# A change to a kernel

A Trainium2 kernel in Tile. Each change is traced through the code before it is run; then its result is given, and at the end why.

## The inputs

From the reference program:

~~~python
D_MODEL = 1024
BATCH = 1
SEQ = 2048
DEPTH = 2
N_A_LAYERS = DEPTH // 2
N_B_LAYERS = DEPTH - N_A_LAYERS
LRU_WIDTH = D_MODEL * 3 // 2
LRU_BLOCKS = 16
LRU_BLOCK_W = LRU_WIDTH // LRU_BLOCKS
CONV_WIDTH = 4
LRU_C = 8.0
N_Q_HEADS = 16
N_KV_HEADS = 2
GROUP = N_Q_HEADS // N_KV_HEADS
HEAD_DIM = 64
ATT_WIDTH = N_Q_HEADS * HEAD_DIM
WINDOW = 128
BLOCK = 128
EPS = 1e-6
kernel_name = "yoco_rglru_swa_sink_alibi_trunk"
_drawn_inputs = setup_inputs
def setup_inputs(seed: int = 0) -> dict:
    key = jax.random.key(seed)
    ks = jax.random.split(key, 20)
    nA, nB, R, D = N_A_LAYERS, N_B_LAYERS, LRU_WIDTH, D_MODEL
    f32 = jnp.float32
    nrm = lambda k, shape, s: jax.random.normal(k, shape, f32) * s
    x = jax.random.normal(ks[0], (BATCH, SEQ, D), f32)
    a_norm_g = 1.0 + nrm(ks[1], (nA, D), 0.02)
    a_w_in = nrm(ks[2], (nA, D, 2 * R), D ** -0.5)
    a_conv_w = nrm(ks[3], (nA, CONV_WIDTH, R), CONV_WIDTH ** -0.5)
    a_conv_b = nrm(ks[4], (nA, R), 0.01)
    a_gate_r_w = nrm(ks[5], (nA, LRU_BLOCKS, LRU_BLOCK_W, LRU_BLOCK_W), LRU_BLOCK_W ** -0.5)
    a_gate_r_b = nrm(ks[6], (nA, R), 0.01)
    a_gate_i_w = nrm(ks[7], (nA, LRU_BLOCKS, LRU_BLOCK_W, LRU_BLOCK_W), LRU_BLOCK_W ** -0.5)
    a_gate_i_b = nrm(ks[8], (nA, R), 0.01)
    a8 = jax.random.uniform(ks[9], (nA, R), f32, 0.9, 0.999)
    a0 = a8 ** (1.0 / LRU_C)
    a_lambda = jnp.log(a0) - jnp.log1p(-a0)
    a_w_out = nrm(ks[10], (nA, R, D), R ** -0.5)
    kv_norm_g = 1.0 + nrm(ks[11], (D,), 0.02)
    w_kv = nrm(ks[12], (D, 2 * N_KV_HEADS * HEAD_DIM), D ** -0.5)
    k_norm_g = 1.0 + nrm(ks[13], (HEAD_DIM,), 0.02)
    b_norm_g = 1.0 + nrm(ks[14], (nB, D), 0.02)
    b_w_in = nrm(ks[15], (nB, D, 2 * ATT_WIDTH), D ** -0.5)
    q_norm_g = 1.0 + nrm(ks[16], (nB, HEAD_DIM), 0.02)
    sinks = nrm(ks[17], (nB, N_Q_HEADS), 0.5)
    b_w_out = nrm(ks[18], (nB, ATT_WIDTH, D), ATT_WIDTH ** -0.5)
    return {"x": x, "a_norm_g": a_norm_g, "a_w_in": a_w_in, "a_conv_w": a_conv_w,
            "a_conv_b": a_conv_b, "a_gate_r_w": a_gate_r_w, "a_gate_r_b": a_gate_r_b,
            "a_gate_i_w": a_gate_i_w, "a_gate_i_b": a_gate_i_b, "a_lambda": a_lambda,
            "a_w_out": a_w_out, "kv_norm_g": kv_norm_g, "w_kv": w_kv, "k_norm_g": k_norm_g,
            "b_norm_g": b_norm_g, "b_w_in": b_w_in, "q_norm_g": q_norm_g, "sinks": sinks,
            "b_w_out": b_w_out}
def setup_inputs(seed=0):
    import zlib
    import numpy as np
    out = dict(_drawn_inputs(seed))
    spreads = {}
    factors = {'a_norm_g': 5.232,
     'a_gate_r_b': 8.0,
     'a_gate_i_b': 8.0,
     'kv_norm_g': 8.0,
     'k_norm_g': 8.0,
     'b_norm_g': 8.0,
     'q_norm_g': 8.0,
     'sinks': 64.0}
    for name, (base, spread) in spreads.items():
        noise = np.random.default_rng([zlib.crc32(name.encode()), seed]).standard_normal(out[name].shape)
        drawn = base * np.exp(spread * noise) if base else spread * noise
        out[name] = __import__('jax').numpy.asarray(drawn.astype(out[name].dtype))
    for name, factor in factors.items():
        out[name] = (out[name] * factor).astype(out[name].dtype)
    return out
~~~

## The kernel

This version passes the check below. Parts that the changes do not touch are left out, as marked.

~~~python
import itertools
import math
from contextlib import ExitStack
import numpy as np
import concourse.bass as bass
import concourse.tile as tile
from concourse import mybir
from concourse.masks import make_identity
from concourse._compat import with_exitstack
F32 = mybir.dt.float32
F16 = mybir.dt.float16
BF16 = mybir.dt.bfloat16
I32 = mybir.dt.int32
U32 = mybir.dt.uint32
AF = mybir.ActivationFunctionType
ALU = mybir.AluOpType
AX = mybir.AxisListType
P = 128
S = 2048
D = 1024
R = 1536
NB = S // P
KD = D // P
KR = R // P
CH = 512
NCH = S // CH
NTRI = 4
HEADS = 16
HD = 64
EPS = 1e-6
GCOLS = 576
NEG = -3.0e38
GAP_QK, GAP_SOFT, GAP_PT, NORM_AT, SPLIT_AT = 700.0, 8000.0, 9500.0, 0, 5
RATE = (3, 2, 2, 2)
LN2_15 = 15.0 * math.log(2.0)
DEBUG = ()
@with_exitstack
def trunk(ctx, tc, x, wA, gw, par, gains, woA, wkv, wB, woB, vec, alib, out, dbg=None):
    nc = tc.nc
    dbg = dbg or {}
    act, dve, pool, pe = nc.scalar, nc.vector, nc.gpsimd, nc.tensor
    cp = ctx.enter_context(tc.tile_pool(name="cp", bufs=1))
    wp = ctx.enter_context(tc.tile_pool(name="wp", bufs=1))
    xpool = ExitStack()
    xp = xpool.enter_context(tc.tile_pool(name="xn", bufs=1))
    tmp = [xp]
    dr = ctx.enter_context(tc.tile_pool(name="dr", bufs=1, space=bass.MemoryType.DRAM))
    psA = ExitStack()
    tpb = [2]
    psum = [psA.enter_context(tc.tile_pool(name="psA", bufs=1, space=bass.MemoryType.PSUM))]
    id16 = xp.tile([P, P], F16, name="id16")
    make_identity(nc, id16)
    id32 = xp.tile([P, P], F32, name="id32")
    make_identity(nc, id32)
    ones = cp.tile([P, P], F32, name="ones")
    dve.memset(ones, 1.0)
    mhalf = cp.tile([P, HEADS], F32, name="mhalf")
    dve.memset(mhalf, -0.5)
    gain = xp.tile([P, 3 * KD], F32, name="gain")
    nc.sync.dma_start(gain, gains)
    gabs = xp.tile([P, 3 * KD], F32, name="gabs")
    dve.scalar_tensor_tensor(gabs, gain, -1.0, gain, ALU.mult, ALU.max)
    pr = xp.tile([P, KR, 8], F32, name="pr")
    nc.sync.dma_start(pr, par.rearrange("p (t c) -> p t c", c=8))
    yD = dr.tile([NB, P, KR, P], F32, name="yD")
    x1D = dr.tile([NB, P, D], F32, name="x1D")
    def pst(shape, dt, tag, name, bufs):
        return psum[0].tile(shape, dt, tag=tag, name=name, bufs=bufs)
    cnt = [0]
    def uniq(s):
        cnt[0] += 1
        return f"{s}_{cnt[0]}"
    def floor2(mx, n, keep):
        tp = pst([n, P], F32, "tp", uniq("f2t"), 2)
        pe.transpose(tp, mx, id32)
        m1 = xp.tile([n, 1], F32, tag="f2m", name=uniq("f2m"), bufs=2)
        dve.tensor_reduce(m1, tp, AX.X, ALU.max)
        m2 = xp.tile([n, 1], F32, tag="f2n", name=uniq("f2n"), bufs=2)
        dve.tensor_scalar(m2, m1, 1e-30, None, ALU.max)
        m3 = xp.tile([n, 1], F32, tag="f2o", name=uniq("f2o"), bufs=2)
        dve.tensor_scalar(m3.bitcast(U32), m2.bitcast(U32), 0x7F800000, None, ALU.bitwise_and)
        dg = xp.tile([n, n], F32, tag="f2d", name=uniq("f2d"), bufs=2)
# ... lines 83 to 86 left out
    def col(name, n=1):
        return tmp[0].tile([P, n], F32, tag=f"{name}{n}", name=uniq(name), bufs=2)
    def mm(o, lhsT, rhs, start, stop):
        pe.matmul(o, lhsT, rhs, start=start, stop=stop, skip_group_check=True)
    cb2 = xp.tile([P, 2], F32, name="cb2")
    cneg = xp.tile([P, KR], F32, name="cneg")
    chalf = xp.tile([P, KR], F32, name="chalf")
    def conv_bounds():
        cabs = xp.tile([P, KR, 5], F32, name="cabs")
        dve.scalar_tensor_tensor(cabs, pr[:, :, 0:5], -1.0, pr[:, :, 0:5], ALU.mult, ALU.max)
        csum = xp.tile([P, KR], F32, name="csum")
        dve.tensor_reduce(csum, cabs[:, :, 0:4], AX.X, ALU.add)
        cmx = xp.tile([P, 2], F32, name="cmx")
        dve.tensor_reduce(cmx[:, 0:1], csum, AX.X, ALU.max)
        dve.tensor_reduce(cmx[:, 1:2], cabs[:, :, 4], AX.X, ALU.max)
        floor2(cmx, 2, cb2)
    def decay():
        nlam = xp.tile([P, KR], F32, name="nlam")
        lamv = pr[:, :, 7]
        dve.tensor_scalar(nlam, lamv, -1.0, None, ALU.mult)
        nal = xp.tile([P, KR], F32, name="nal")
        dve.tensor_tensor(nal, nlam, lamv, ALU.min)
        ee = xp.tile([P, KR], F32, name="ee")
        act.activation(ee, nal, AF.Exp)
        e2 = xp.tile([P, KR], F32, name="e2")
        dve.tensor_scalar(e2, ee, 2.0, None, ALU.add)
        e3 = xp.tile([P, KR], F32, name="e3")
        dve.reciprocal(e3, e2)
        sv = xp.tile([P, KR], F32, name="sv")
        dve.tensor_tensor(sv, ee, e3, ALU.mult)
        s2 = xp.tile([P, KR], F32, name="s2")
        dve.tensor_tensor(s2, sv, sv, ALU.mult)
        hn = xp.tile([P, KR], F32, name="hn")
        dve.tensor_scalar(hn, s2, 1.0 / 17.0, 1.0 / 15.0, ALU.mult, ALU.add)
        for d in (13, 11, 9, 7, 5, 3, 1):
            dve.tensor_tensor(hn, hn, s2, ALU.mult)
            dve.tensor_scalar(hn, hn, 1.0 / d, None, ALU.add)
        dve.tensor_tensor(hn, hn, sv, ALU.mult)
        sp = xp.tile([P, KR], F32, name="sp")
        dve.tensor_scalar(sp, nlam, 0.0, None, ALU.max)
        dve.scalar_tensor_tensor(sp, hn, 2.0, sp, ALU.mult, ALU.add)
        dve.tensor_scalar(cneg, sp, -8.0, None, ALU.mult)
        dve.tensor_scalar(chalf, sp, 4.0, None, ALU.mult)
    def wtile(name):
        return wp.tile([P, 2, 3072], F16, tag="W", name=name, bufs=4)
    def absmax_rows(src, nk, gcol, dest):
        a = col("amx", nk)
        dve.tensor_reduce(a, src, AX.X, ALU.max, apply_absolute_value=True)
        dve.tensor_tensor(a, a, gabs[:, gcol : gcol + nk], ALU.mult)
        dve.tensor_reduce(dest, a, AX.X, ALU.max)
    def row_scales(nk, gcol, inv):
        gs = col("gs", nk)
        dve.tensor_scalar(gs, gain[:, gcol : gcol + nk], inv, 16384.0, ALU.mult, ALU.mult)
        return gs
    def split_flat(src, scale, hi, lo):
        act.activation(hi, src, AF.Copy, scale=scale)
        dve.scalar_tensor_tensor(lo, src, scale, hi, ALU.mult, ALU.subtract)
    def rstd10(ss):
        var = col("var")
        dve.tensor_scalar(var, ss, 1.0 / D, EPS, ALU.mult, ALU.add)
        rs = col("rs")
        pool.tensor_tensor(rs, var, mhalf[:, 0:1], ALU.pow)
        r10 = col("r10")
        dve.tensor_scalar(r10, rs, 1024.0, None, ALU.mult)
        return r10
    def normalize(xb, hi, lo):
        ss = col("ss")
        act.activation(lo.bitcast(BF16), xb, AF.Square, accum_out=ss)
        split_flat(xb, rstd10(ss), hi, lo)
    def transpose_to(parts, dest):
        for w in range(2):
            tp = pst([P, KD, P], F16, "tp", uniq("xt"), tpb[0])
            for k in range(KD):
                pe.transpose(tp[:, k], parts[w][:, k * P : (k + 1) * P], id16)
            if w == 0:
                act.copy(dest[:, w], tp)
            else:
                dve.tensor_copy(dest[:, w], tp)
    def flip(src, dest):
        nc.sync.dma_start_transpose(dest, src)
    def run_side(side, n):
        for _ in range(n):
            if next(side, None) is None:
                return
    def drain(g):
        for _ in g or ():
            pass
    PASSES = ((0, 0), (0, 1), (1, 0))
    p1pool = ExitStack()
    p1 = p1pool.enter_context(tc.tile_pool(name="p1", bufs=1, side="right"))
    ymx = xp.tile([P, NCH, KR], F32, name="ymx")
    xnT = [xp.tile([P, 2 * KD * CH], F16, name=f"xnT{c}") for c in range(NCH)]
    xnV = [t.rearrange("p (w k n) -> p w k n", w=2, k=KD) for t in xnT]
    uhist = xp.tile([P, KR, 3], F32, name="uhist")
    hlast = xp.tile([P, KR], F32, name="hlast")
    def stx(name, shape, dt=F32):
        return p1.tile(shape, dt, tag="st", name=uniq(name), bufs=3)
    def load_x(c, b, dst):
        nc.sync.dma_start(dst, x[c * CH + b * P : c * CH + (b + 1) * P, :])
    def turn_x(c, b, parts):
        transpose_to(parts, xnV[c][:, :, :, b * P : (b + 1) * P])
    def xparts(i):
        if i % 2 == 0:
            t = p1.tile([P, 2, D], F16, tag="xhl", name=uniq("xhl"), bufs=1)
            return t[:, 0], t[:, 1]
        return tuple(p1.tile([P, D], F16, tag=f"ri{w}", name=uniq("xri"), bufs=4) for w in range(2))
    def norm_chunk(c):
        for b in range(CH // P):
            xb = stx("xb", [P, D])
            load_x(c, b, xb)
            yield 1
            t = p1.tile([P, 2, D], F16, tag="xhl", name=uniq("xhl"), bufs=1)
            normalize(xb, t[:, 0], t[:, 1])
            flip(t.rearrange("p w d -> p (w d)"), xnV[c].rearrange("p w k n -> p (w k) n")[:, :, b * P : (b + 1) * P])
            yield 1
    def prep_part(g, part, W):
        st = []
        for h in range(2):
            t = stx("st", [P, 4, 384])
            c0 = part * R + g * 384
            nc.sync.dma_start(
                t, wA[:, c0 : c0 + 384].rearrange("(k p) c -> p k c", p=P)[:, 4 * h : 4 * h + 4]
            )
            st.append(t)
        yield 1
        mx = col("mx", 2)
        for h in range(2):
            absmax_rows(st[h], 4, 4 * h, mx[:, h : h + 1])
            yield 1
        m = col("m")
        dve.tensor_reduce(m, mx, AX.X, ALU.max)
        pw = col("pw%d" % part)
        floor2(m, 1, pw)
        inv = col("inv")
        dve.reciprocal(inv, pw)
        gs = row_scales(KD, 0, inv)
        w = wtile(uniq("w")).rearrange("p a (k c) -> p a k c", k=KD)
        W["w%d" % part], W["p%d" % part] = w, pw
        for k in range(KD):
            split_flat(st[k // 4][:, k % 4], gs[:, k : k + 1], w[:, 0, k], w[:, 1, k])
            if k % 2:
                yield 1
    def prep_gates(g, W):
        st = stx("gst", [P, 2 * GCOLS])
        nc.sync.dma_start(st, gw[g])
        yield 1
        m = col("m")
        dve.tensor_reduce(m, st, AX.X, ALU.max, apply_absolute_value=True)
        yield 1
        pw = col("pwg")
        floor2(m, 1, pw)
        inv = col("inv")
        dve.reciprocal(inv, pw)
        sc = col("gsc")
        dve.tensor_scalar(sc, inv, 16384.0, None, ALU.mult)
        w = p1.tile([P, 2, 2, GCOLS], F16, tag="gw", name=uniq("gw"), bufs=2)
        for i in range(2):
            split_flat(st[:, i * GCOLS : (i + 1) * GCOLS], sc, w[:, 0, i], w[:, 1, i])
            yield 1
        W["gt"], W["pg"] = w, pw
    def scales_x(g, W):
        px = W["p0"]
        b1 = col("b1")
        dve.tensor_scalar(b1, px, cb2[:, 0:1], 4096.0, ALU.mult, ALU.mult)
        b2 = col("b2")
        dve.scalar_tensor_tensor(b2, cb2[:, 1:2], 2.0, b1, ALU.mult, ALU.add)
        pb = col("pb")
        dve.tensor_scalar(pb.bitcast(U32), b2.bitcast(U32), 0x7F800000, None, ALU.bitwise_and)
        ipb = col("ipb")
        dve.reciprocal(ipb, pb)
        cws = col("cws")
        dve.tensor_scalar(cws, ipb, px, 1.0 / 1024.0, ALU.mult, ALU.mult)
        cbs = col("cbs")
        dve.tensor_scalar(cbs, ipb, 16384.0, None, ALU.mult)
        cw = xp.tile([P, 3, 5], F32, tag="cwS", name=uniq("cwS"), bufs=2)
        dve.tensor_scalar(cw[:, :, 0:4], pr[:, 3 * g : 3 * g + 3, 0:4], cws, None, ALU.mult)
        dve.tensor_scalar(cw[:, :, 4:5], pr[:, 3 * g : 3 * g + 3, 4:5], cbs, None, ALU.mult)
        isig = col("isig")
        dve.tensor_scalar(isig, pb, 2.0**-14, None, ALU.mult)
        W["cw"], W["isig"], W["pb"] = cw, isig, pb
    def scales_g(W):
        rsc = col("rsc")
        dve.tensor_scalar(rsc, W["pb"], W["pg"], 2.0**-28, ALU.mult, ALU.mult)
        gsc = col("gsc2")
        dve.tensor_scalar(gsc, W["p1"], 2.0**-24, None, ALU.mult)
        W["rsc"], W["gsc"] = rsc, gsc
    def prep(g, W):
        yield from prep_part(g, 0, W)
        scales_x(g, W)
        yield from prep_part(g, 1, W)
        yield from prep_gates(g, W)
        scales_g(W)
    def proj(w, j, c, name):
        o = pst([P, CH], F32, "mm", name, 6)
        n = 0
        for wi, xi in PASSES:
            for k in range(KD):
                mm(o, w[:, wi, k, j * P : (j + 1) * P], xnV[c][:, xi, k, :], n == 0, n == 3 * KD - 1)
                n += 1
        return o
    def unit(g, c, W, last=False):
        xs, hls, gss = [], [], []
        def inx(j):
            t = 3 * g + j
            o = proj(W["w0"], j, c, uniq("pu"))
            u = p1.tile([P, CH + 3], F32, tag="u", name=uniq("u"), bufs=3)
            act.copy(u[:, 3:], o)
            if c == 0:
                pool.memset(u[:, 0:3], 0.0)
            else:
                pool.tensor_copy(u[:, 0:3], uhist[:, t])
            if c + 1 < NCH:
                pool.tensor_copy(uhist[:, t], u[:, CH : CH + 3])
            xc = p1.tile([P, CH], F32, tag="xc", name=uniq("xc"), bufs=4)
            cw = W["cw"]
            dve.tensor_scalar(xc, u[:, 0:CH], cw[:, j, 0:1], cw[:, j, 4:5], ALU.mult, ALU.add)
            for d in range(1, 4):
                dve.scalar_tensor_tensor(xc, u[:, d : d + CH], cw[:, j, d : d + 1], xc, ALU.mult, ALU.add)
            hl = p1.tile([P, 2, CH], F16, tag="hl", name=uniq("hl"), bufs=4)
            act.copy(hl[:, 0], xc)
            dve.tensor_tensor(hl[:, 1], xc, hl[:, 0], ALU.subtract)
            xs.append(xc)
            hls.append(hl)
        def ing(j):
            o = proj(W["w1"], j, c, uniq("pg"))
            gs = p1.tile([P, CH], F32, tag="gs", name=uniq("gs"), bufs=4)
            act.activation(gs, o, AF.Sigmoid, scale=W["gsc"])
            dve.scalar_tensor_tensor(gs, o, W["gsc"], gs, ALU.mult, ALU.mult)
            gss.append(gs)
        def gate(w):
            gt = W["gt"]
            o = [pst([P, CH], F32, "mm", uniq("pr"), 6) for _ in range(3)]
            for j in range(3):
                for n, (wi, xi) in enumerate(PASSES):
                    mm(o[j], gt[:, wi, w, j * P : (j + 1) * P], hls[j][:, xi], n == 0, False)
            for n, (wi, xi) in enumerate(PASSES):
                mm(o[0][96:128], gt[:, wi, w, 384:416], hls[1][:, xi], False, n == 2)
                mm(o[1][0:64], gt[:, wi, w, 416:480], hls[0][:, xi], False, n == 2)
            for n, (wi, xi) in enumerate(PASSES):
                mm(o[1][64:128], gt[:, wi, w, 480:544], hls[2][:, xi], False, n == 2)
                mm(o[2][0:32], gt[:, wi, w, 544:576], hls[1][:, xi], False, n == 2)
            row = []
            for j in range(3):
                t = 3 * g + j
                v = p1.tile([P, CH], F32, tag=f"ri{w}", name=uniq("ri"), bufs=4)
                act.activation(v, o[j], AF.Sigmoid, bias=pr[:, t, 5 + w : 6 + w], scale=W["rsc"])
                row.append(v)
            return row
        def decayed(ra):
            qs = []
            for j in range(3):
                t = 3 * g + j
                q = p1.tile([P, CH], F32, tag="q", name=uniq("q"), bufs=3)
                act.activation(q, ra[j], AF.Tanh, scale=chalf[:, t : t + 1])
                qs.append(q)
            for j in range(3):
                t = 3 * g + j
                act.activation(ra[j], ra[j], AF.Exp, scale=cneg[:, t : t + 1])
            for j in range(3):
                act.activation(qs[j], qs[j], AF.Sqrt)
            return qs
        def recur(j, a, i, q):
            t = 3 * g + j
            dve.scalar_tensor_tensor(i, xs[j], W["isig"], i, ALU.mult, ALU.mult)
            dve.scalar_tensor_tensor(q, a, 1.0, q, ALU.add, ALU.mult)
            dve.tensor_tensor(i, i, q, ALU.mult)
            h = p1.tile([P, CH], F32, tag="h", name=uniq("h"), bufs=2)
            init = 0.0 if c == 0 else hlast[:, t : t + 1]
            dve.tensor_tensor_scan(h, a, i, init, ALU.mult, ALU.add)
            if c + 1 < NCH:
                pool.tensor_copy(hlast[:, t : t + 1], h[:, CH - 1 : CH])
            return h
        def emit_y(j, h):
            t = 3 * g + j
            gs = gss[j]
            dve.tensor_tensor(gs, h, gs, ALU.mult)
            dve.tensor_reduce(ymx[:, c, t : t + 1], gs, AX.X, ALU.max, apply_absolute_value=True)
            pool.dma_start(
                yD[4 * c : 4 * c + 4, :, t, :].rearrange("b p n -> p b n"),
                gs.rearrange("p (b n) -> p b n", n=P),
            )
        for j in range(3):
            inx(j)
            yield 1
        if not last:
            for j in range(3):
                ing(j)
# ... lines 374 to 377 left out
            for j in range(3):
                emit_y(j, recur(j, r[j], i[j], q[j]))
        else:
            ing(0)
            yield 1
# ... lines 383 to 392 left out
    part0 = prep_part(0, 0, W0)
    xs2 = [wtile(f"xs{i}").rearrange("p a c -> p (a c)").bitcast(F32) for i in range(2)]
    xb0 = [xs2[b // 3][:, (b % 3) * D : (b % 3 + 1) * D] for b in range(6)]
    load_x(0, 0, xb0[0])
    load_x(0, 1, xb0[1])
    next(part0)
    load_x(0, 2, xb0[2])
    load_x(0, 3, xb0[3])
    parts = {}
    for b in range(4):
        parts[b] = xparts(b)
        normalize(xb0[b], *parts[b])
        if b > 0:
            turn_x(0, b - 1, parts[b - 1])
        if b < 2:
            next(part0)
        if b == 1:
            next(part0)
    turn_x(0, 3, parts[3])
    drain(part0)
    conv_bounds()
    scales_x(0, W0)
    def first_side():
        yield from prep_part(0, 1, W0)
        yield from prep_gates(0, W0)
        decay()
        scales_g(W0)
    def side0():
        for c in range(1, NCH):
            yield from norm_chunk(c)
            yield "chunk"
    def w_out_scale():
        omx = xp.tile([P, KR], F32, name="omx")
        for k in range(KR):
            st = stx("wst", [P, D])
            nc.sync.dma_start(st, woA[k * P : (k + 1) * P, :])
            yield 1
            dve.tensor_reduce(omx[:, k : k + 1], st, AX.X, ALU.max, apply_absolute_value=True)
        om = col("m")
        dve.tensor_reduce(om, omx, AX.X, ALU.max)
        yield 1
        floor2(om, 1, pwo)
        iwo = xp.tile([P, 1], F32, name="iwo")
        dve.reciprocal(iwo, pwo)
        dve.tensor_scalar(swo, iwo, 16384.0, None, ALU.mult)
    wo = []
    def w_out_prep(q):
        w = wtile(uniq("wo")).rearrange("p a (k c) -> p a k c", k=3)
        wo.append(w)
        for k in range(3):
            st = stx("wst", [P, D])
            nc.sync.dma_start(st, woA[(3 * q + k) * P : (3 * q + k + 1) * P, :])
            yield 1
            split_flat(st, swo, w[:, 0, k], w[:, 1, k])
    def y_scale(c):
        ym = col("m")
        dve.tensor_reduce(ym, ymx[:, c], AX.X, ALU.max)
        floor2(ym, 1, py[c])
        iy = col("iy")
        dve.reciprocal(iy, py[c])
        dve.tensor_scalar(sy[c], iy, 16384.0, None, ALU.mult)
        dve.tensor_scalar(cA[c], py[c], pwo, 2.0**-28, ALU.mult, ALU.mult)
    pwo = xp.tile([P, 1], F32, name="pwo")
    swo = xp.tile([P, 1], F32, name="swo")
    py, sy, cA = ([xp.tile([P, 1], F32, name=f"{n}{c}") for c in range(NCH)] for n in ("py", "sy", "cA"))
    W = W0
    for g in range(NTRI):
        Wn = {}
        if g == 0:
            side = itertools.chain(first_side(), side0())
        elif g + 1 < NTRI:
            side = prep(g + 1, Wn)
        else:
            side = itertools.chain(w_out_scale(), w_out_prep(0), w_out_prep(1))
        for c in range(NCH):
            last = g == NTRI - 1 and c == NCH - 1
            if last:
                drain(side)
                side = w_out_prep(2)
            if g == 0 and c == NCH - 1:
                side = prep(1, Wn)
            for _ in unit(g, c, W, last):
                run_side(side, RATE[g] if not (g == 0 and c == 0) else 5)
            if g == 0 and c + 1 < NCH:
                while next(side, "chunk") != "chunk":
                    pass
            if g == NTRI - 1 and not last and c > 0:
                y_scale(c - 1)
        drain(side)
        W = Wn
    y_scale(NCH - 2)
    drain(w_out_prep(3))
    y_scale(NCH - 1)
    p1pool.close()
    bw = ctx.enter_context(tc.tile_pool(name="bw", bufs=1, side="right", reuse_waits="tile"))
    wq = [bw.tile([P, 2, 2, 2 * D], F16, name=f"wq{i}") for i in range(4)]
    wk = bw.tile([P, 2, KD, 256], F16, name="wk")
    vecs = bw.tile([P, 144], F32, name="vecs")
    xT = [bw.tile([P, 2 * KD, P], F16, name=f"xT{i}") for i in range(2)]
    nc.sync.dma_start(vecs, vec)
    pB = {k: bw.tile([P, 1], F32, name=f"pw_{k}") for k in ("kv", "q", "g", "o")}
    swb = bw.tile([P, 1], F32, name="swb")
    def out_block(b):
        c = b // 4
        base = xnT[b % 3].bitcast(F32)
        yb = base[:, 0 : KR * P]
        nc.sync.dma_start(yb, yD[b].rearrange("p t n -> p (t n)"))
        xb = base[:, KR * P : KR * P + D]
        nc.sync.dma_start(xb, x[b * P : (b + 1) * P, :])
        h0 = 2 * (KR * P + D)
        yh = [xnT[b % 3][:, h0 + i * KR * P : h0 + (i + 1) * KR * P] for i in range(2)]
        split_flat(yb, sy[c], *yh)
        o = [pst([P, CH], F32, "mm", uniq("po"), 6) for _ in range(2)]
        for lo, hi in ((0, 9), (9, KR)):
            for n in range(2):
                i = 0
                for t in range(lo, hi):
                    for yi, wi in PASSES:
                        mm(
                            o[n],
                            yh[yi][:, t * P : (t + 1) * P],
                            wo[t // 3][:, wi, t % 3, n * CH : (n + 1) * CH],
                            t == 0 and yi == 0 and wi == 0,
                            t == KR - 1 and wi == 1,
                        )
                yield 1
        for n in range(2):
            xs_ = xb[:, n * CH : (n + 1) * CH]
            dve.scalar_tensor_tensor(xs_, o[n], cA[c], xs_, ALU.mult, ALU.add)
        pool.dma_start(x1D[b], xb)
    stg = [0]
    def bstage(n):
        stg[0] += 1
        return xnT[3].bitcast(F32)[:, (stg[0] % 2) * 2048 : (stg[0] % 2) * 2048 + n]
    def prep_rows(load, pieces, nk, gcol, key):
        mx = col("bmx", pieces)
# ... lines 529 to 547 left out
    def load_kv(i):
        st = bstage(KD * 256).rearrange("p (k c) -> p k c", k=KD)
        nc.sync.dma_start(st, wkv.rearrange("(k p) c -> p k c", p=P))
        return st, wk[:, 0], wk[:, 1]
    def load_wB(half):
        def f(i):
            st = bstage(2 * D).rearrange("p (k c) -> p k c", k=2)
            nc.sync.dma_start(
                st, wB[2 * i * P : (2 * i + 2) * P, half * D : (half + 1) * D].rearrange("(k p) c -> p k c", p=P)
            )
            v = wq[i][:, :, :, half * D : (half + 1) * D]
            return st, v[:, 0], v[:, 1]
        return f
    def w_outB_scale():
        omb = col("omb", 4)
        for i in range(4):
            st = bstage(2 * D)
            nc.sync.dma_start(
                st.rearrange("p (k c) -> p k c", k=2),
                woB[2 * i * P : (2 * i + 2) * P, :].rearrange("(k p) c -> p k c", p=P),
            )
            yield 1
            dve.tensor_reduce(omb[:, i : i + 1], st, AX.X, ALU.max, apply_absolute_value=True)
        m = col("m")
        dve.tensor_reduce(m, omb, AX.X, ALU.max)
        yield 1
        floor2(m, 1, pB["o"])
        iwb = col("inv")
        dve.reciprocal(iwb, pB["o"])
        dve.tensor_scalar(swb, iwb, 16384.0, None, ALU.mult)
    side = itertools.chain(
        prep_rows(load_kv, 1, KD, KD, "kv"),
        prep_rows(load_wB(0), 4, 2, 2 * KD, "q"),
        prep_rows(load_wB(1), 4, 2, 2 * KD, "g"),
        w_outB_scale(),
    )
    for b in range(NB):
        for _ in out_block(b):
            run_side(side, 2 if b else 0)
        if b == NB - 3:
            drain(side)
            fx = xnT[3].bitcast(F32)[:, 0:D]
            nc.sync.dma_start(fx, x1D[0])
            fh = xnT[3][:, 2 * D : 4 * D]
            normalize(fx, fh[:, 0:D], fh[:, D : 2 * D])
            flip(fh, xT[0])
    xpool.close()
    psA.close()
    psum[0] = ctx.enter_context(tc.tile_pool(name="psB", bufs=1, space=bass.MemoryType.PSUM, reuse_waits="tile"))
    p3 = ctx.enter_context(tc.tile_pool(name="p3", bufs=1, reuse_waits="tile"))
    tmp[0] = p3
    wob = [wtile(uniq("wob")).rearrange("p a b -> p (a b)") for _ in range(3)]
    yhl = wob[2][:, 4 * D : 6 * D]
    ppx = wtile("ppx").rearrange("p a b -> p (a b)")
    xhl = ppx[:, 0 : 2 * D]
    pT = ppx[:, 2 * D : 4 * D].rearrange("p (w h n) -> p w h n", w=2, h=8)
    pU = ppx[:, 4 * D : 6 * D].rearrange("p (w h n) -> p w h n", w=2, h=8)
    def orow(wi, k):
        i = 3 * wi + k % 3 if k < 6 else 2 * wi + k - 6
        return wob[k // 3][:, i * D : (i + 1) * D]
    def prep_out(k):
        stw = p3.tile([P, D], F32, tag="f4", name=uniq("wst"), bufs=2)
        nc.sync.dma_start(stw, woB[k * P : (k + 1) * P, :])
        split_flat(stw, swb, orow(0, k), orow(1, k))
    gg = p3.tile([P, HD], F32, name="gg")
    dve.scalar_tensor_tensor(gg, vecs[:, 0:64], 0.125, vecs[:, 64:128], ALU.mult, ALU.mult)
    ggm = p3.tile([P, 1], F32, name="ggm")
    dve.tensor_reduce(ggm, gg, AX.X, ALU.max, apply_absolute_value=True)
    dve.tensor_scalar(ggm, ggm, 2.0**-20, None, ALU.max)
    pgg = p3.tile([P, 1], F32, name="pgg")
    dve.tensor_scalar(pgg.bitcast(U32), ggm.bitcast(U32), 0x7F800000, None, ALU.bitwise_and)
    igg = p3.tile([P, 1], F32, name="igg")
    dve.reciprocal(igg, pgg)
    gk = p3.tile([P, HD], F32, name="gk")
    dve.tensor_scalar(gk, gg, igg, 2048.0, ALU.mult, ALU.mult)
    qsc = p3.tile([P, HEADS], F32, name="qsc")
    ssc = p3.tile([P, HEADS], F32, name="ssc")
# ... lines 625 to 628 left out
    iss = p3.tile([P, 1], F32, name="iss")
    dve.tensor_scalar(iss, igg, 2.0**15, None, ALU.mult)
    al = p3.tile([P, 2 * P], F32, name="al")
    nc.sync.dma_start(al, alib)
    dve.tensor_scalar(al, al, iss, None, ALU.mult)
    negt = p3.tile([P, P], F32, name="negt")
    pool.affine_select(negt, ones, [[1, P]], ALU.is_gt, 0.0, base=0, channel_multiplier=-1)
    mask = p3.tile([P, P], I32, name="mask")
    dve.tensor_copy(mask, negt)
    dve.tensor_scalar(negt, negt, NEG, None, ALU.mult)
    def eps_of(key, name):
        i = p3.tile([P, 1], F32, name=name + "i")
        dve.reciprocal(i, pB[key])
        e = p3.tile([P, 1], F32, name=name)
        dve.tensor_scalar(i, i, 2.0**24, None, ALU.mult)
        dve.tensor_tensor(e, i, i, ALU.mult)
        dve.tensor_scalar(e, e, EPS, None, ALU.mult)
        return e
    epsk = eps_of("kv", "epsk")
    epsq = eps_of("q", "epsq")
    gscB = p3.tile([P, 1], F32, name="gscB")
    dve.tensor_scalar(gscB, pB["g"], 2.0**-24, None, ALU.mult)
    cB = p3.tile([P, 1], F32, name="cB")
    dve.tensor_scalar(cB, pB["o"], pB["kv"], 2.0**-31, ALU.mult, ALU.mult)
    st = [dict() for _ in range(NB)]
    def proj3(o, xt, w, n0, n1):
        i = 0
        for xi, wi in PASSES:
            for k in range(KD):
                mm(o, xt[:, xi * KD + k, :], w(wi, k)[:, n0:n1], i == 0, i == 3 * KD - 1)
                i += 1
                if i % 4 == 0:
                    yield 4 * (n1 - n0) / 2.4
    def qrow(wi, k):
        return wq[k // 2][:, wi, k % 2, :]
    def kvrow(wi, k):
        return wk[:, wi, k, :]
    def fetch(b):
        xb = p3.tile([P, D], F32, tag="x1", name=uniq("x1"), bufs=4)
        nc.sync.dma_start(xb, x1D[b])
        st[b]["x1"] = xb
    def norm(b):
        normalize(st[b]["x1"], xhl[:, 0:D], xhl[:, D : 2 * D])
        flip(xhl, xT[b % 2])
    def project(b):
        d = st[b]
        xt = xT[b % 2]
        kv = pst([P, 256], F32, "mm", uniq("pkv"), 3)
        yield from proj3(kv, xt, kvrow, 0, 256)
        kn = p3.tile([P, 2, HD], F32, tag="kn", name=uniq("kn"), bufs=1)
        kss = col("kss", 2)
# ... lines 680 to 685 left out
        kd = p3.tile([P, 2, 2, 2, HD], F16, tag="kd", name=uniq("kd"), bufs=1)
# ... lines 687 to 692 left out
        kt = p3.tile([P, 2, 2, 2, P], F16, tag="kT", name=uniq("kT"), bufs=2)
        flip(
            kd.rearrange("p h w r d -> p (h w r d)"), kt.rearrange("p h w r n -> p (h w) r n")[:, :, 1, :]
        )
        if b == 0:
            pool.memset(kt[:, :, :, 0, :], 0.0)
        else:
            pool.tensor_copy(kt[:, :, :, 0, :], st[b - 1]["kT"][:, :, :, 1, :])
        d["kT"] = kt
        v32 = p3.tile([P, 2, HD], F32, tag="v32", name=uniq("v32"), bufs=2)
        act.activation(v32, kv[:, 128:256].rearrange("p (h d) -> p h d", h=2), AF.Copy, scale=2.0**-21)
        vt = p3.tile([P, 2, 2, 2, HD], F16, tag="vt", name=uniq("vt"), bufs=2)
        act.copy(vt[:, 0, :, 0], v32)
        pool.tensor_tensor(vt[:, 0, :, 1], v32, vt[:, 0, :, 0], ALU.subtract)
        vd = p3.tile([P, 2, HD], F32, tag="vd", name=uniq("vd"), bufs=1)
        if b == 0:
            pool.tensor_scalar(vd, v32, -1.0, None, ALU.mult)
        else:
            pool.tensor_tensor(vd, st[b - 1]["v32"], v32, ALU.subtract)
        act.copy(vt[:, 1, :, 0], vd)
        pool.tensor_tensor(vt[:, 1, :, 1], vd, vt[:, 1, :, 0], ALU.subtract)
        d["v32"], d["vt"] = v32, vt
        qn = p3.tile([P, HEADS, HD], F32, tag="f4", name=uniq("qn"), bufs=2)
        qh = p3.tile([P, HEADS, 2, HD], F16, tag="qh", name=uniq("qh"), bufs=1)
        sq = qh.rearrange("p h r d -> p (h r d)").bitcast(F32)
        qss = col("qss", HEADS)
        for n in range(2):
            o = pst([P, CH], F32, "mm", uniq("pq"), 3)
            yield from proj3(o, xt, qrow, n * CH, n * CH + CH)
            sl = qn[:, 8 * n : 8 * n + 8].rearrange("p h d -> p (h d)")
            act.activation(sq[:, n * CH : n * CH + CH], o, AF.Square)
# ... lines 724 to 733 left out
    def split_q(b):
        d = st[b]
        qn, qh = d["qn"], d["qh"]
        act.copy(qh[:, :, 0], qn)
        dve.tensor_tensor(qh[:, :, 1], qn, qh[:, :, 0], ALU.subtract)
        qT = p3.tile([P, HEADS, P], F16, tag="qT", name=uniq("qT"), bufs=1)
        flip(qh.rearrange("p h r d -> p (h r d)"), qT)
        d["qT"] = qT
    def project_gate(b):
        d = st[b]
        xt = xT[b % 2]
        gs = p3.tile([P, D], F32, tag="gs", name=uniq("gs"), bufs=2)
        for n in range(2):
            o = pst([P, CH], F32, "mm", uniq("pg"), 3)
            yield from proj3(o, xt, qrow, D + n * CH, D + n * CH + CH)
            sl = gs[:, n * CH : n * CH + CH]
            act.activation(sl, o, AF.Sigmoid, scale=gscB)
            dve.scalar_tensor_tensor(sl, o, gscB, sl, ALU.mult, ALU.mult)
        d["gs"] = gs
    def attend(b):
        d = st[b]
        qT, kt, vt = d["qT"], d["kT"], d["vt"]
        s = p3.tile([P, HEADS, P], F32, tag="s", name=uniq("s"), bufs=1)
# ... lines 757 to 762 left out
        def soft(n):
            hs = slice(8 * n, 8 * n + 8)
            dve.tensor_tensor(mt[:, hs], mr[:, hs], ssc[:, hs], ALU.mult)
            dve.tensor_tensor(mt[:, hs], mt[:, hs], vecs[:, 128 + 8 * n : 136 + 8 * n], ALU.max)
            dve.tensor_scalar(bi[:, hs], mt[:, hs], -1.0, LN2_15, ALU.mult, ALU.add)
            for h in range(8 * n, 8 * n + 8):
                dve.tensor_scalar(s[:, h], s[:, h], ssc[:, h : h + 1], bi[:, h : h + 1], ALU.mult, ALU.add)
            act.activation(s[:, hs], s[:, hs], AF.Exp)
            dve.tensor_tensor(sk[:, hs], vecs[:, 128 + 8 * n : 136 + 8 * n], bi[:, hs], ALU.add)
            act.activation(sk[:, hs], sk[:, hs], AF.Exp)
        def norms(n):
            hs = slice(8 * n, 8 * n + 8)
            dve.tensor_reduce(lsum[:, hs], s[:, hs], AX.X, ALU.add)
            dve.tensor_tensor(lsum[:, hs], lsum[:, hs], sk[:, hs], ALU.add)
            dve.reciprocal(rl[:, hs], lsum[:, hs])
        def scale_gate(n):
            hs = slice(8 * n, 8 * n + 8)
            gv = d["gs"].rearrange("p (h d) -> p h d", d=HD)
            pool.tensor_tensor(gv[:, hs], gv[:, hs], rl[:, hs].unsqueeze(2).to_broadcast([P, 8, HD]), ALU.mult)
        def cut(n):
            hs = slice(8 * n, 8 * n + 8)
            ph = p3.tile([P, 2, 8, P], F16, tag="ph", name=uniq("ph"), bufs=2)
            dve.tensor_copy(ph[:, 0], s[:, hs])
            dve.tensor_tensor(ph[:, 1], s[:, hs], ph[:, 0], ALU.subtract)
            return ph
        def turn(n, ph):
            flip(ph.rearrange("p w h n -> p (w h n)"), pT.rearrange("p w h n -> p (w h) n"))
            for w in range(2):
                pool.affine_select(
                    pU[:, w], pT[:, w], [[0, 8], [-1, P]], ALU.is_gt, 0.0, base=0, channel_multiplier=1
                )
        def weigh(n, y):
            for q4 in range(2):
                o = pst([P, 4, 2, HD], F32, "po", uniq("po"), 2)
                for i in range(4):
                    h = 4 * q4 + i
                    of = o[:, i].rearrange("p a d -> p (a d)")
                    mm(of, pT[:, 0, h], vt[:, 0, n].rearrange("p a d -> p (a d)"), True, False)
                    mm(of, pU[:, 0, h], vt[:, 1, n].rearrange("p a d -> p (a d)"), False, False)
                    mm(o[:, i, 0], pT[:, 1, h], vt[:, 0, n, 0], False, False)
                    mm(o[:, i, 0], pU[:, 1, h], vt[:, 1, n, 0], False, True)
                c0 = n * CH + q4 * 256
                yv = y[:, c0 : c0 + 256].rearrange("p (h d) -> p h d", d=HD)
                act.copy(yv, o[:, :, 1])
                dve.tensor_tensor(yv, yv, o[:, :, 0], ALU.add)
                if q4 == 0:
                    yield 800
        for hp in range(8):
            o = pst([P, 2, 2 * P], F32, "s", uniq("s"), 3)
            for i in range(2):
                h = 2 * hp + i
                for w in range(2):
                    mm(o[:, i], qT[:, h], kt[:, h // 8, w].rearrange("p r n -> p (r n)"), w == 0, w == 1)
            sl = s[:, 2 * hp : 2 * hp + 2]
            act.copy(sl, o[:, :, P:])
# ... lines 818 to 835 left out
        y = p3.tile([P, D], F32, tag="f4", name=uniq("y"), bufs=2)
        yield from weigh(0, y)
        turn(1, c1)
        scale_gate(1)
        yield GAP_PT
        yield from weigh(1, y)
        dve.tensor_tensor(y, y, d["gs"], ALU.mult)
        ya = col("ya")
# ... lines 844 to 855 left out
        yT = p3.tile([P, 2 * KD, P], F16, tag="yT", name=uniq("yT"), bufs=1)
        flip(yhl, yT)
        d["yT"] = yT
    def finish(b):
        d = st[b]
        yT = d["yT"]
        for n in range(2):
            o = pst([P, CH], F32, "mm", uniq("pf"), 3)
            yield from proj3(o, yT, orow, n * CH, n * CH + CH)
            sl = d["x1"][:, n * CH : n * CH + CH]
            dve.scalar_tensor_tensor(sl, o, d["co"], sl, ALU.mult, ALU.add)
        pool.dma_start(out[b * P : (b + 1) * P, :], d["x1"])
    def between(b):
        if b + 3 < NB:
            fetch(b + 3)
        if 0 < b and b + 1 < NB:
            yield from project(b + 1)
        if b > 0:
            if b == NB - 1:
                yield from project_gate(b)
            for i, t in enumerate(finish(b - 1)):
                if i == SPLIT_AT and b + 1 < NB:
                    split_q(b + 1)
                yield t
        if b + 2 < NB:
            for i, t in enumerate(project_gate(b + 1)):
                if i == NORM_AT:
                    norm(b + 2)
                if b == 0 and i == SPLIT_AT:
                    split_q(1)
                yield t
                if b == 0 and i < KD:
                    prep_out(i)
    def weave(main, fill):
        debt = 0.0
        for gap in main:
            debt += gap
            while fill is not None and debt > 0:
                t = next(fill, None)
                if t is None:
                    fill = None
                else:
                    debt -= t
        drain(fill)
    fetch(0)
    fetch(1)
    fetch(2)
    norm(1)
    drain(project(0))
    for i, t in enumerate(project_gate(0)):
        if i == SPLIT_AT:
            split_q(0)
    drain(project(1))
    for b in range(NB):
        weave(attend(b), between(b))
    drain(finish(NB - 1))
_OUTS = [((S, D), "float32")]
def _layout(inputs):
    f = lambda n: np.ascontiguousarray(np.asarray(inputs[n]), dtype=np.float32)
    wr, wi = f("a_gate_r_w")[0], f("a_gate_i_w")[0]
    gw = np.zeros((NTRI, P, 2, GCOLS), np.float32)
    for g in range(NTRI):
        for i, w in enumerate((wr, wi)):
            b = w[4 * g : 4 * g + 4]
            o = gw[g, :, i]
            o[0:96, 0:96] = b[0]
            o[96:128, 96:128] = b[1][0:32, 0:32]
            o[0:64, 128:192] = b[1][32:96, 32:96]
            o[64:128, 192:256] = b[2][0:64, 0:64]
            o[0:32, 256:288] = b[2][64:96, 64:96]
            o[32:128, 288:384] = b[3]
            o[0:64, 384:416] = b[1][32:96, 0:32]
            o[96:128, 416:480] = b[1][0:32, 32:96]
            o[0:32, 480:544] = b[2][64:96, 0:64]
            o[64:128, 544:576] = b[2][0:64, 64:96]
    par = np.zeros((P, KR, 8), np.float32)
    par[:, :, 0:4] = f("a_conv_w")[0].reshape(4, KR, P).transpose(2, 1, 0)
    for c, n in ((4, "a_conv_b"), (5, "a_gate_r_b"), (6, "a_gate_i_b"), (7, "a_lambda")):
        par[:, :, c] = f(n)[0].reshape(KR, P).T
    gains = np.concatenate(
        [g.reshape(KD, P).T for g in (f("a_norm_g")[0], f("kv_norm_g"), f("b_norm_g")[0])], axis=1
    )
    vec = np.broadcast_to(
        np.concatenate([f("q_norm_g")[0], f("k_norm_g"), f("sinks")[0]])[None, :], (P, 144)
    )
    slopes = np.exp2(-8.0 * np.arange(1, HEADS + 1, dtype=np.float32) / HEADS).astype(np.float32)
    q, j = np.arange(P)[:, None], np.arange(P)[None, :]
    dist = np.where(j <= q, q - j, q - j + P).astype(np.float32)
    alib = -slopes[None, :2, None] * dist[:, None, :]
    return {
        "x": f("x")[0],
        "wA": f("a_w_in")[0],
        "gw": gw.reshape(NTRI, P, 2 * GCOLS),
        "par": par.reshape(P, KR * 8),
        "gains": gains,
        "woA": f("a_w_out")[0],
        "wkv": f("w_kv"),
        "wB": f("b_w_in")[0],
        "woB": f("b_w_out")[0],
        "vec": vec,
        "alib": alib.reshape(P, 2 * P).astype(np.float32),
    }
def kernel(**inputs):
    import concourse.bacc as _bacc
    from concourse.bass_utils import run_bass_kernel_spmd as _run
    nc = _bacc.Bacc("TRN2", target_bir_lowering=False, num_devices=1)
    arrays, args = {}, []
    for name, a in _layout(inputs).items():
        a = np.ascontiguousarray(a)
        arrays[f"in_{name}_dram"] = a
        args.append(
            nc.dram_tensor(f"in_{name}_dram", a.shape, mybir.dt.from_np(a.dtype), kind="ExternalInput").ap()
        )
    for i, (shape, dtype) in enumerate(_OUTS):
        dt = mybir.dt.from_np(np.dtype(dtype))
        args.append(nc.dram_tensor(f"out_{i}_dram", shape, dt, kind="ExternalOutput").ap())
    with tile.TileContext(nc) as tc:
        trunk(tc, *args)
    r = _run(nc, [arrays], core_ids=[0])
    return r.results[0]["out_0_dram"].reshape(1, S, D)
~~~

## The check

Each version is built for the chip and then run in the instruction-level simulator with its race detector on. The run must end, and the outputs must be finite and agree with the reference within bounds. A version can fail by a data race, a semaphore race, a deadlock, NaN or inf, wrong values, a read of memory that it has not written, or a refusal by the build. The simulator fills memory that was never written with NaN and refuses most reads of bytes that still belong to an earlier tile. Tile gives a tile its slot at its first write; tiles of one tag take their slots in the order in which the code first writes them, while other ready work may be reordered; a deadlock over slots is found when the kernel is built. The race detector takes semaphore waits and drains, with what follows from them, as order. Queue order serves between TensorE's matmuls and transposes, except in the row-tile case below; on another engine it does not order a compute instruction's write after an earlier compute instruction's read, whatever the distance. It also counts as data races, when nothing orders them, two engines on one PSUM bank and 32-partition quadrant, reads included; two matmuls from different row tiles of one tiling mode into one bank and quadrant; and two Pool instructions in which different Q7 cores both read or both write the same 16 partitions, the cores being counted from each operand's start partition. A wait on an engine's compute instruction covers its earlier compute instructions. Most reads of SBUF or PSUM bytes last written under another tensor's name are refused, padding included.

## Change 1, to the kernel above

~~~diff
--- before.py
+++ after.py
@@ -28,10 +28,13 @@
 HEADS = 16
 HD = 64
 EPS = 1e-6
-GCOLS = 576
+GCOLS = 480
 NEG = -3.0e38
 GAP_QK, GAP_SOFT, GAP_PT, NORM_AT, SPLIT_AT = 700.0, 8000.0, 9500.0, 0, 5
 RATE = (3, 2, 2, 2)
+LATE = (0, 0, 0, 0, 0, 0)
+X_RING = (4, 5, 0, 1)
+HL_RING = (2, 3)
 LN2_15 = 15.0 * math.log(2.0)
 DEBUG = ()
 @with_exitstack
@@ -164,10 +167,11 @@
                 dve.tensor_copy(dest[:, w], tp)
     def flip(src, dest):
         nc.sync.dma_start_transpose(dest, src)
-    def run_side(side, n):
-        for _ in range(n):
-            if next(side, None) is None:
-                return
+    def run_side(side, n, late=0):
+        with tc.high_priority(offset=-late):
+            for _ in range(n):
+                if next(side, None) is None:
+                    return
     def drain(g):
         for _ in g or ():
             pass
@@ -192,12 +196,13 @@
         return tuple(p1.tile([P, D], F16, tag=f"ri{w}", name=uniq("xri"), bufs=4) for w in range(2))
     def norm_chunk(c):
         for b in range(CH // P):
-            xb = stx("xb", [P, D])
-            load_x(c, b, xb)
-            yield 1
-            t = p1.tile([P, 2, D], F16, tag="xhl", name=uniq("xhl"), bufs=1)
-            normalize(xb, t[:, 0], t[:, 1])
-            flip(t.rearrange("p w d -> p (w d)"), xnV[c].rearrange("p w k n -> p (w k) n")[:, :, b * P : (b + 1) * P])
+            xb = xb0[X_RING[b]]
+            if c > 1:
+                load_x(c, b, xb)
+                yield 1
+            t = xb0[HL_RING[(4 * c + b) % 2]].bitcast(F16)
+            normalize(xb, t[:, 0:D], t[:, D : 2 * D])
+            flip(t, xnV[c].rearrange("p w k n -> p (w k) n")[:, :, b * P : (b + 1) * P])
             yield 1
     def prep_part(g, part, W):
         st = []
@@ -286,6 +291,7 @@
         return o
     def unit(g, c, W, last=False):
         xs, hls, gss = [], [], []
+        b3 = p1.tile([P, 2, CH], F16, tag="b3", name=uniq("b3"), bufs=2)
         def inx(j):
             t = 3 * g + j
             o = proj(W["w0"], j, c, uniq("pu"))
@@ -305,6 +311,8 @@
             hl = p1.tile([P, 2, CH], F16, tag="hl", name=uniq("hl"), bufs=4)
             act.copy(hl[:, 0], xc)
             dve.tensor_tensor(hl[:, 1], xc, hl[:, 0], ALU.subtract)
+            r = slice(32 * j, 32 * j + 32)
+            nc.sync.dma_start(b3[r], hl[r])
             xs.append(xc)
             hls.append(hl)
         def ing(j):
@@ -320,11 +328,9 @@
                 for n, (wi, xi) in enumerate(PASSES):
                     mm(o[j], gt[:, wi, w, j * P : (j + 1) * P], hls[j][:, xi], n == 0, False)
             for n, (wi, xi) in enumerate(PASSES):
-                mm(o[0][96:128], gt[:, wi, w, 384:416], hls[1][:, xi], False, n == 2)
-                mm(o[1][0:64], gt[:, wi, w, 416:480], hls[0][:, xi], False, n == 2)
-            for n, (wi, xi) in enumerate(PASSES):
-                mm(o[1][64:128], gt[:, wi, w, 480:544], hls[2][:, xi], False, n == 2)
-                mm(o[2][0:32], gt[:, wi, w, 544:576], hls[1][:, xi], False, n == 2)
+                for j in range(3):
+                    r = slice(32 * j, 32 * j + 32)
+                    mm(o[j][r], gt[0:96, wi, w, 384 + 32 * j : 416 + 32 * j], b3[0:96, xi], False, n == 2)
             row = []
             for j in range(3):
                 t = 3 * g + j
@@ -409,6 +415,8 @@
         if b == 1:
             next(part0)
     turn_x(0, 3, parts[3])
+    for b in range(CH // P):
+        load_x(1, b, xb0[X_RING[b]])
     drain(part0)
     conv_bounds()
     scales_x(0, W0)
@@ -417,10 +425,6 @@
         yield from prep_gates(0, W0)
         decay()
         scales_g(W0)
-    def side0():
-        for c in range(1, NCH):
-            yield from norm_chunk(c)
-            yield "chunk"
     def w_out_scale():
         omx = xp.tile([P, KR], F32, name="omx")
         for k in range(KR):
@@ -459,7 +463,7 @@
     for g in range(NTRI):
         Wn = {}
         if g == 0:
-            side = itertools.chain(first_side(), side0())
+            side = itertools.chain(first_side(), norm_chunk(1))
         elif g + 1 < NTRI:
             side = prep(g + 1, Wn)
         else:
@@ -469,13 +473,11 @@
             if last:
                 drain(side)
                 side = w_out_prep(2)
-            if g == 0 and c == NCH - 1:
-                side = prep(1, Wn)
+            if g == 0 and c > 0:
+                drain(side)
+                side = norm_chunk(c + 1) if c + 1 < NCH else prep(1, Wn)
             for _ in unit(g, c, W, last):
-                run_side(side, RATE[g] if not (g == 0 and c == 0) else 5)
-            if g == 0 and c + 1 < NCH:
-                while next(side, "chunk") != "chunk":
-                    pass
+                run_side(side, RATE[g] if not (g == 0 and c == 0) else 5, LATE[g if g or c else 4])
             if g == NTRI - 1 and not last and c > 0:
                 y_scale(c - 1)
         drain(side)
@@ -583,7 +585,7 @@
     )
     for b in range(NB):
         for _ in out_block(b):
-            run_side(side, 2 if b else 0)
+            run_side(side, 2 if b else 0, LATE[5])
         if b == NB - 3:
             drain(side)
             fx = xnT[3].bitcast(F32)[:, 0:D]
@@ -918,20 +920,21 @@
         for i, w in enumerate((wr, wi)):
             b = w[4 * g : 4 * g + 4]
             o = gw[g, :, i]
-            o[0:96, 0:96] = b[0]
-            o[96:128, 96:128] = b[1][0:32, 0:32]
-            o[0:64, 128:192] = b[1][32:96, 32:96]
-            o[64:128, 192:256] = b[2][0:64, 0:64]
-            o[0:32, 256:288] = b[2][64:96, 64:96]
-            o[32:128, 288:384] = b[3]
-            o[0:64, 384:416] = b[1][32:96, 0:32]
-            o[96:128, 416:480] = b[1][0:32, 32:96]
-            o[0:32, 480:544] = b[2][64:96, 0:64]
-            o[64:128, 544:576] = b[2][0:64, 64:96]
+            for j in range(3):
+                m = [r for r in range(P) if r // 32 != j]
+                o[np.ix_(m, [j * P + r for r in m])] = b[j]
+            o[0:96, 384:480] = b[3]
+    perm = []
+    for g in range(NTRI):
+        for j in range(3):
+            m = iter(range(96 * (4 * g + j), 96 * (4 * g + j + 1)))
+            for r in range(P):
+                perm.append(96 * (4 * g + 3) + r if r // 32 == j else next(m))
+    perm = np.array(perm)
     par = np.zeros((P, KR, 8), np.float32)
-    par[:, :, 0:4] = f("a_conv_w")[0].reshape(4, KR, P).transpose(2, 1, 0)
+    par[:, :, 0:4] = f("a_conv_w")[0][:, perm].reshape(4, KR, P).transpose(2, 1, 0)
     for c, n in ((4, "a_conv_b"), (5, "a_gate_r_b"), (6, "a_gate_i_b"), (7, "a_lambda")):
-        par[:, :, c] = f(n)[0].reshape(KR, P).T
+        par[:, :, c] = f(n)[0].reshape(R)[perm].reshape(KR, P).T
     gains = np.concatenate(
         [g.reshape(KD, P).T for g in (f("a_norm_g")[0], f("kv_norm_g"), f("b_norm_g")[0])], axis=1
     )
@@ -944,11 +947,11 @@
     alib = -slopes[None, :2, None] * dist[:, None, :]
     return {
         "x": f("x")[0],
-        "wA": f("a_w_in")[0],
+        "wA": f("a_w_in")[0][:, np.concatenate([perm, R + perm])],
         "gw": gw.reshape(NTRI, P, 2 * GCOLS),
         "par": par.reshape(P, KR * 8),
         "gains": gains,
-        "woA": f("a_w_out")[0],
+        "woA": f("a_w_out")[0][perm],
         "wkv": f("w_kv"),
         "wB": f("b_w_in")[0],
         "woB": f("b_w_out")[0],
~~~

### Trace

1. The diff, hunk by hunk.
- `GCOLS` 576 → 480; new `LATE` (all zero), `X_RING`, `HL_RING`. Touches tag `gw` and the `gst` tile of tag `st`.
- `run_side` wraps its body in `tc.high_priority(offset=-late)`.
- `norm_chunk` uses `xb0[4,5,0,1]` as input and `xb0[2,3]` as hi/lo staging; these are views of `xs0`, `xs1` (tag `W`).
- `unit`: new tile `b3`, [P,2,512] F16, bufs 2, pool `p1`.
- `inx`: new SBUF-to-SBUF DMA `b3[r] <- hl[r]` on the sync queue.
- `gate`: four cross matmuls per pass become three, K=96, M=32, PSUM tag `mm`.
- Prologue: four `load_x(1, b, ...)` after `turn_x(0, 3, ...)`.
- `side0` removed; the main loop drains and replaces `side` per chunk.
- `_layout`: new gate packing; `perm` applied to `par`, `wA`, `woA`.

2. Does the permutation agree with the gate packing? For g=0, j=0: rows 0..31 take channels 288..319, rows 32..127 take 0..95. For j=1: rows 32..63 take 320..351, the others 96..191 in order. For j=2: rows 64..95 take 352..383. For g=3, j=2: block 15 starts at 1440, rows 64..95 take 1504..1535. `perm` has 4·3·128 = 1536 entries, each channel once. `o[np.ix_(m, [j * P + r for r in m])] = b[j]` puts block j on the same 96 rows and columns, input index on rows; rows and columns 32j..32j+31 stay zero. `o` is a view of `gw`, so the assignment lands. `wA` permutes both halves (`perm`, `R + perm`), `par` all eight columns, `woA` its rows, so `y` and its consumer agree.

3. Block 3 through `b3`. `b3[r] <- hl[r]` for j = 0, 1, 2 fills partitions 0..95 with block-3 inputs 0..95 in order, both hi and lo. The matmul `gt[0:96, wi, w, 384 + 32 * j : 416 + 32 * j]` against `b3[0:96, xi]` gives block-3 outputs 32j..32j+31 on `o[j][32j:32j+32]`, the rows that hold those channels. The largest column is 480 = `GCOLS`. Are unwritten bytes read? Only partitions 0..95 are read, and `for j in range(3): inx(j)` precedes both branches of `unit`, so all three DMAs come first. The calls to `gate` lie in the omitted part of `unit`.

4. PSUM accumulation. Each `o[j]` is its own 512-column fp32 bank. The first matmul (`n == 0`) starts over all 128 partitions. The Trainium skill, "PSUM — Partial Sum Buffer", states that such a matmul clears the bits of the quadrants it writes and sets them on its columns, so the later non-start matmuls add. On rows 32j.. the main passes give zero and block 3 adds onto it. Is a row-tile conflict introduced? Both new operands start at partition 0, and the outputs start at 0, 32 and 64 in three separate banks. All writes come from row position 0, where TensorE queue order serves.

5. `xb0` views. A `W` tile is 6144 F16 = 3072 F32 = three blocks of D. `xb0[0..2]` lie in `xs0`, `xb0[3..5]` in `xs1`. The prologue loads chunk 1 into 4, 5, 0, 1 after all four `normalize(xb0[b], ...)` calls, so blocks 0 and 1 are overwritten after their reads in program order; Tile places those waits. `HL_RING[(4c+b) % 2]` alternates 2, 3, 2, 3, never an `X_RING` member. Bitcast to F16 each gives 2048 elements, matching 16 × 128 in `flip`. Byte offsets 8192 and 0 meet the 32-byte alignment. `normalize` writes lo (scratch), hi, then lo, under the same tile name, before `flip` reads. For c = 2, 3 `load_x` refills each block before its `normalize`.

6. Generator order. In unit (0,0), three `inx` yields give 15 `next` calls. `prep_part(0, 1)` yields 1+2+4 = 7 and `prep_gates` 4; call 12 sets `W["gt"]`, runs `decay` and `scales_g`, then block 0 of `norm_chunk(1)`; calls 13..15 do blocks 1..3. So `w1`, `gsc`, `rsc` exist before `ing(0)`. The removed "chunk" loop guaranteed that `xnT[c+1]` was issued before its use; `drain(side)` at the head of c = 1, 2, 3 now does so for chunks 1, 2, 3. `LATE` indices run 0..5 in a tuple of six.

7. Slots of tag `W`, bufs 4. First writes: `xs0`, `xs1`, `w0`, `w1`. `xs0` and `xs1` now live until the flips of `norm_chunk(3)`. Could the fifth tile wait for ever? It comes from `prep(1, Wn)` at c = 3, after `drain(side)` has issued the last access to both, and those accesses need no `W` slot. Tag `b3`: one tile per unit, released after that unit's gates, which need only earlier work. No cycle forms. The sync queue mixes plain DMAs with transposes; the Trainium skill, "DMA: Bandwidth & Descriptors", says a transpose beside ordinary DMAs needs nothing, and all transposes remain one stream.

8. SBUF per partition. Change: `b3` +4096, `gw` 9216 → 7680, tag `st` still 6144 per slot; net +2560. `xhl` stays through `xparts`.
- `p1`: st 18432, xhl 4096, ri0+ri1 16384, gw 7680, u 3×2080 = 6240, xc+hl+gs 24576, q 6144, h 4096, b3 4096: 91744.
- `wp` 49152; `xnT` 65536; `cp` 576; `id16`+`id32` 768. Running total 207776.
- Small `xp` tiles, taking 32-byte rounding: gain, gabs, pr, cb2, cneg, chalf, cabs, csum, cmx 1088; nine `decay` tiles 576; ymx, uhist, hlast, omx, iwo/pwo/swo, py/sy/cA 960; four `f2` tags 256; cwS 128; 26 printed `col` tags × 64 = 1664. Sum 4672.
- Total 212448. The Trainium skill, "SBUF — State Buffer", gives about 208 KiB usable (about 212,800), which leaves about 400 bytes.
The omitted lines of `floor2` and `prep_rows` may add tags that cannot be counted here. On the printed lines the kernel fits, narrowly. The later `bw` pool is unchanged.

9. `tc.high_priority`. The Trainium skill does not say what it does. Every offset passed is zero, and data dependencies are still tracked per tile, so values do not depend on it.

10. Weighing. No printed line gives a certain fault. The open risk is a build refusal for space, with about 400 bytes of margin under the assumed rounding and some small tags unseen; after it comes the new priority context. The riskiest new access is the matmul read of `b3[0:96, xi]`, closed by `nc.sync.dma_start(b3[r], hl[r])` running for all three j before any gate. The forecast is a pass.

Verdict before the run: it passes the check (chance of passing: 64 in 100).

### Result

The version passed the check.

## Why change 1 passed

A near version failed with a data race:

~~~text
PsumBankConflict: PSUM bank conflict (core 0): PE WRITE(pr_160_765) and the earlier PE WRITE(pr_160_765) both use PSUM bank 6, partitions 64-95, and nothing orders them: the earlier instruction is PE instruction #446 and engine PE is only synchronized with PE instructions through #320. PSUM collision: two Tensor Engine matmuls from different row tiles (stationary operands at SBUF partitions 0 and 32, tiling mode 32x32) write the same PSUM bank quadrant (partitions 64-95 and 64-95) without ordering. The PE array runs different row tiles of one tiling mode concurrently; on trn2 this is NRT error 1004 (PSUM_COLLISION) at 4 or more fp32 columns per matmul and silently wrong sums at 1-2 columns.
[cut]
~~~

From that version to this one (the hunks that bear on the fault; 9 others are left out):

~~~diff
--- before.py
+++ after.py
@@ -287,4 +292,5 @@
     def unit(g, c, W, last=False):
         xs, hls, gss = [], [], []
+        b3 = p1.tile([P, 2, CH], F16, tag="b3", name=uniq("b3"), bufs=2)
         def inx(j):
             t = 3 * g + j
@@ -306,4 +312,6 @@
             act.copy(hl[:, 0], xc)
             dve.tensor_tensor(hl[:, 1], xc, hl[:, 0], ALU.subtract)
+            r = slice(32 * j, 32 * j + 32)
+            nc.sync.dma_start(b3[r], hl[r])
             xs.append(xc)
             hls.append(hl)
@@ -321,10 +329,7 @@
                     mm(o[j], gt[:, wi, w, j * P : (j + 1) * P], hls[j][:, xi], n == 0, False)
             for n, (wi, xi) in enumerate(PASSES):
-                for i in range(3):
-                    ri = slice(32 * i, 32 * i + 32)
-                    for d in range(2):
-                        j = (i + 1 + d) % 3
-                        c0 = 384 + 32 * d
-                        mm(o[j][32 * j : 32 * j + 32], gt[ri, wi, w, c0 : c0 + 32], hls[i][ri, xi], False, n == 2)
+                for j in range(3):
+                    r = slice(32 * j, 32 * j + 32)
+                    mm(o[j][r], gt[0:96, wi, w, 384 + 32 * j : 416 + 32 * j], b3[0:96, xi], False, n == 2)
             row = []
             for j in range(3):
~~~

The riskiest place is the second matmul loop of `gate`, which adds block 3 into `o[j][32j:32j+32]`. The line that keeps it right is `mm(o[j][r], gt[0:96, wi, w, 384 + 32 * j : 416 + 32 * j], b3[0:96, xi], False, n == 2)`. Both operands start at partition 0, so each bank receives these writes from one row position. `nc.sync.dma_start(b3[r], hl[r])` makes that possible by gathering the three 32-partition pieces into one tile.

The near version read `gt[ri, ...]` and `hls[i][ri, xi]` in place, with `j = (i + 1 + d) % 3`. There j = 2 comes from i = 0, d = 1 and from i = 1, d = 0. Both write partitions 64-95 of `o[2]`, with stationary operands at partitions 0 and 32. The message gives the same numbers for `pr_160_765` in bank 6, tiling mode 32x32, so this is likely the pair.

The rule stands in the message, and the Trainium skill, "PSUM — Partial Sum Buffer", agrees: different row tiles of one tiling mode must not write one bank and quadrant unsynchronised, and on trn2 this raises error 1004 at four or more fp32 columns. These matmuls write 512. Neither version was run on a chip.

The trace in hindsight. The forecast was right. Step 4 decided it: it asked about row tiles and closed on both operands starting at partition 0, the fault that the near version shows.

The count in step 8 holds on the printed lines: 26 `col` tags in `xp`, with `bmx` at two widths, take 1664 bytes, so the total is 212448 and the margin about 400. That sum still rested on an assumed 32-byte rounding and on left-out lines of `floor2` and `prep_rows`. Step 3 leaned on the omitted part of `unit`, and step 9 on unknown behaviour of `tc.high_priority`. The pass settles the space doubt and shows that the build accepts that context at offset zero.

To carry over. When a change adds small matmuls that accumulate into a slice of a PSUM tile, list for each bank and quadrant the start partition of the stationary operand of every writer. Two different starts in one tiling mode need explicit ordering, another bank or quadrant, or operands brought to one start partition, as by the gather here.
